# A change to a kernel

A Trainium2 kernel in Tile. Each change is traced through the code before it is run; then its result is given, and at the end why.

## The inputs

From the reference program:

~~~python
D_MODEL = 1024
BATCH = 1
SEQ = 1024
DEPTH = 1
CTX_LEN = 256
GRID_W = 64
D_MIX = D_MODEL
W_A = D_MIX // 4
W_B = D_MIX // 4
W_C = D_MIX // 4
W_D = D_MIX - W_A - W_B - W_C
MLSTM_HEADS = 4
MLSTM_HD = W_A // MLSTM_HEADS
MLSTM_CHUNK = 64
SGU_GROUPS = 4
SGU_GD = W_B // SGU_GROUPS
SGU_CHUNK = 128
CONV_WIDTH = 31
CONV_PAD = CONV_WIDTH // 2
S5_P = 16
S5_GROUPS = W_D // S5_P
S5_N = 64
D_FF = -(-8 * D_MODEL // (3 * 256)) * 256
ALPHA = (2 * DEPTH) ** 0.25
BETA = (8 * DEPTH) ** -0.25
LN_EPS = 1e-5
OFF_B = 4 * W_A + 4 * MLSTM_HEADS
OFF_C = OFF_B + 2 * W_B
OFF_D = OFF_C + 2 * W_C
P_IN = OFF_D + W_D
_first_inputs = first_inputs
_narrow_inputs = first_inputs
CHUNK = 64
Q_BLOCK = 128
PLE_DIM = 256
EPS = 1e-6
ROPE_THETA = 500000.0
RET_HEADS = 8
RET_DK = 64
RET_DV = 64
RET_THETA = 10000.0
RET_W = RET_HEADS * RET_DV
DSA_HEADS = 8
DSA_HEAD_DIM = 64
DSA_ROPE = DSA_HEAD_DIM // 4
DSA_NOPE = DSA_HEAD_DIM - DSA_ROPE
DSA_LATENT = 128
DSA_VDIM = 64
TOPK_MAX = 256
def setup_inputs(seed=0):
    out = dict(first_inputs(seed))
    for name, value in second_inputs(seed + 1).items():
        if name != "x":
            out[name + "_2"] = value
    return out
def setup_inputs(seed=0):
    import zlib
    import numpy as np
    out = dict(_drawn_inputs(seed))
    spreads = {}
    factors = {'s5_glu_b': 8.0,
     'norm_mix_2': 7.404,
     'ret_norm_2': 8.0,
     'kv_norm_2': 8.0,
     'w_uk_2': 5.832,
     'norm_ple_2': 64.0,
     'p_2': 3.643,
     'w_ple_gate_2': 5.474,
     'w_ple_proj_2': 3.646}
    for name, (base, spread) in spreads.items():
        noise = np.random.default_rng([zlib.crc32(name.encode()), seed]).standard_normal(out[name].shape)
        drawn = base * np.exp(spread * noise) if base else spread * noise
        out[name] = jnp.asarray(drawn.astype(out[name].dtype))
    for name, factor in factors.items():
        out[name] = (out[name] * factor).astype(out[name].dtype)
    return out
~~~

## The kernel

This version passes the check below. Parts that the changes do not touch are left out, as marked.

~~~python
import heapq
import math
import numpy as np
from contextlib import ExitStack
from itertools import chain
import concourse.bass as bass
import concourse.tile as tile
from concourse import mybir
F32 = mybir.dt.float32
F32R = mybir.dt.float32r
I32 = mybir.dt.int32
AF = mybir.ActivationFunctionType
# ... lines 13 to 19 left out
DFF = 2816
# ... lines 21 to 59 left out
def dap(t, off, ap):
    return bass.AP(tensor=t.tensor, offset=t.offset + off, ap=ap)
def pipe(items, background=None):
    items = iter(items)
    open_ = []
    more = True
    while more or open_:
        g = next(items, None)
        if g is None:
            more = False
        else:
            open_.append(g)
        open_ = [g for g in open_ if next(g, None) is not None]
        if background is not None:
            background()
def steps(n):
    for _ in range(n):
        yield 1
def rounds(items, dt):
    items = iter(items)
    open_ = []
    more = True
    while more or open_:
        g = next(items, None)
        if g is None:
            more = False
        else:
            open_.append(g)
        open_ = [g for g in open_ if next(g, None) is not None]
        yield dt
def merge(*streams):
    h = [(t, i, g) for i, (t, g) in enumerate(streams)]
    heapq.heapify(h)
    while h:
        t, i, g = heapq.heappop(h)
        dt = next(g, None)
        if dt is not None:
            heapq.heappush(h, (t + dt, i, g))
# ... lines 98 to 104 stand in the diff
        self.sm = es.enter_context(tc.tile_pool(name="sm", bufs=4))
        self.mm = es.enter_context(tc.tile_pool(name="mm", bufs=4, space=PSUM))
# ... lines 107 to 112 stand in the diff
        if len(shape) == 2:
            return t
        nm = "abcd"[:len(shape) - 1]
        return t.rearrange(f"p ({' '.join(nm)}) -> p {' '.join(nm)}", **dict(zip(nm, shape[1:])))
    def wpage(self, name, dt=F32R, shape=[128, 1024]):
        return self.page(name, dt, shape)
    def ctile(self, shape, name, dt=F32):
        return self.const.tile(shape, dt, name=name)
    def colvec(self, dst, src, off, n):
        self.nc.sync.dma_start(dst, dap(src, off, [[1, 128], [128, n // 128]]))
# ... lines 123 to 125 left out
    def bcast(self, dst, src, off, n):
        self.nc.sync.dma_start(dst, dap(src, off, [[0, 128], [1, n]]))
    def wload(self, src_ap, shape, scale=None):
        raw = self.raw(shape)
        self.nc.sync.dma_start(raw, src_ap)
        hi = self.wpage("whi", shape=shape)
        lo = self.wpage("wlo", shape=shape)
        self.split(hi, lo, raw, scale)
        return hi, lo
    def raw(self, shape=[128, 1024]):
        return self.view(self.rp.tile([128, 1024], F32, name="raw", tag="raw"), shape)
    def split(self, hi, lo, raw, scale=None):
        nc = self.nc
        if scale is None:
            nc.scalar.activation(hi, raw, AF.Copy)
            nc.vector.tensor_tensor(lo, raw, hi, op=ALU.subtract)
        else:
            nc.scalar.activation(hi, raw, AF.Copy, scale=scale)
            nc.vector.scalar_tensor_tensor(lo, raw, scale, hi, op0=ALU.mult, op1=ALU.subtract)
    def gemm(self, ps, pairs):
        nc = self.nc
        n = len(pairs)
        for k, ((ah, al), (bh, bl)) in enumerate(pairs):
            nc.tensor.matmul(ps, ah, bh, start=k == 0, stop=False)
            nc.tensor.matmul(ps, ah, bl, start=False, stop=False)
            nc.tensor.matmul(ps, al, bh, start=False, stop=k == n - 1)
    def gemm_steps(self, ps, pairs, c, first=False):
        nc = self.nc
        n = len(pairs)
        for k, ((ah, al), (bh, bl)) in enumerate(pairs):
            if k % c == 0 and not (first and k == 0):
                yield 1
            nc.tensor.matmul(ps, ah, bh, start=k == 0, stop=False)
            nc.tensor.matmul(ps, ah, bl, start=False, stop=False)
            nc.tensor.matmul(ps, al, bh, start=False, stop=k == n - 1)
# ... lines 161 to 168 left out
    def ln_stats(self, v):
        nc = self.nc
        W = v.shape[1]
        n = -(-W // 512)
        st = self.sm.tile([128, n, 6], F32, name="ln_st")
        for i in range(n):
            nc.vector.bn_stats(st[:, i, :], v[:, i * (W // n):(i + 1) * (W // n)])
        mv = self.sm.tile([128, 2], F32, name="ln_mv")
        nc.vector.bn_aggr(mv, st)
# ... lines 178 to 197 left out
def wo_load(k, w_out, wo):
    nc, page = k.nc, k.page
    mn = k.col('mlstm_norm_w')
    for kk in range(8):
        raw = k.raw()
        nc.sync.dma_start(raw, dap(w_out, kk * 131072, [[1024, 128], [1, 1024]]))
        hl = page("whi", F32R), page("wlo", F32R)
        k.split(*hl, raw, mn[:, kk:kk + 1] if kk < 2 else None)
        wo.append(hl)
        yield 4
class Front:
    def __init__(self, k, y_s, mod_s, x, wo, w_fi, have, act, res, res2):
        self.k, self.y_s, self.mod_s, self.x, self.wo, self.w_fi, self.have, self.act, self.res, self.res2 = k, y_s, mod_s, x, wo, w_fi, have, act, res, res2
        self.B, self.acc, self.hf = {n: [] for n in ('11', '21', '22', 't1', 't2', 't3', 't4')}, {}, []
    def setup(self):
# ... lines 213 to 216 left out
        self.s1, self.t1 = s1, t1 = cols[:, 2], cols[:, 3]
        nc.vector.scalar_tensor_tensor(s1, cols[:, 0], 1.0, k.col('ln1_w'), op0=ALU.add, op1=ALU.mult)
        nc.vector.scalar_tensor_tensor(t1, cols[:, 0], 1.0, k.col('ln1_b'), op0=ALU.add, op1=ALU.mult)
        nc.vector.tensor_add(t1, t1, cols[:, 1])
        self.g1b = k.page("g1b")
        k.bcast(self.g1b, mod_s, 2048, 1024)
    def items(self):
        while len(self.wo) < 8 or not self.have.issuperset(('mod', 'sgu', 'conv', 's5', ('y', 3))):
            yield iter(())
        self.setup()
        for t in YT:
            while ('y', t) not in self.have:
                yield iter(())
            yield self.tile_in(t)
        for _ in range(WF):
            yield iter(())
        self.ffn = Ffn(self.k, self.B, self.w_fi, self.act)
        yield self.ffn.first()
    def tile_in(self, t):
        k, nc, page, wo = self.k, self.k.nc, self.k.page, self.wo
# ... lines 237 to 241 left out
        for g in range(2):
            pt = k.ax.tile([128, 512], F32, name="ax")
# ... lines 244 to 246 left out
            nc.vector.tensor_tensor(yl[:, g * 512:g * 512 + 512], pt, yh[:, g * 512:g * 512 + 512], op=ALU.subtract)
# ... lines 248 to 250 left out
        for _ in range(WA):
            yield 1
        for g in range(2):
            ps = k.mm.tile([128, 512], F32, name="mm")
            cs = slice(g * 512, g * 512 + 512)
            pairs = [((yh[:, i * 128:i * 128 + 128], yl[:, i * 128:i * 128 + 128]), (wo[i][0][:, cs], wo[i][1][:, cs])) for i in range(8)]
            if t == YT[-1]:
                yield from k.gemm_steps(ps, pairs, GS, g == 0)
            else:
                k.gemm(ps, pairs)
# ... lines 261 to 263 left out
        for _ in range(WB):
# ... lines 265 to 277 left out
        pt = k.ax.tile([128, 512], F32, name="ax")
# ... lines 279 to 281 left out
    def low_half(self):
        k, nc, page, s1, t1 = self.k, self.k.nc, self.k.page, self.s1, self.t1
        for i in range(8):
            if i and i % HC == 0:
                yield 1
            if i % 2 == 0:
                ph = [page(f"h{c}{i}", F32R, [128, 2, 512]) for c in "hl"]
                hf = page(f"hf{i}", shape=[128, 2, 512])
            hi, lo, f = ph[0][:, i % 2], ph[1][:, i % 2], hf[:, i % 2]
            pt = self.turned(0, i)
            nc.scalar.activation(hi, pt, AF.Identity, scale=s1[:, i:i + 1], bias=t1[:, i:i + 1])
            if i in HTA:
                nc.scalar.activation(f, pt, AF.Identity, scale=s1[:, i:i + 1], bias=t1[:, i:i + 1])
            else:
                nc.vector.tensor_scalar(f, pt, s1[:, i:i + 1], t1[:, i:i + 1], op0=ALU.mult, op1=ALU.add)
            (nc.vector if i % 2 else nc.gpsimd).tensor_tensor(lo, f, hi, op=ALU.subtract)
            self.B['11' if i < 4 else '21'].append((hi, lo))
            self.hf.append(f)
    def high_half(self):
        k, nc, page, s1, t1, hf, B = self.k, self.k.nc, self.k.page, self.s1, self.t1, self.hf, self.B
        fs, sp = [], {}
        def split(n, i, x):
            if i % 2 == 0:
                sp[n] = [page(f"{n}{c}{i}", F32R, [128, 2, 512]) for c in "hl"]
            hi, lo = (x[:, i % 2] for x in sp[n])
            nc.scalar.activation(hi, x, AF.Copy)
            nc.vector.tensor_tensor(lo, x, hi, op=ALU.subtract)
            B[n].append((hi, lo))
        for i in range(4):
            if i:
                yield 1
            f = page(f"hg{i}", shape=[128, 2, 512])
            fs.append(f)
            for q in range(2):
                c = slice(i + 4 * q, i + 4 * q + 1)
                nc.scalar.activation(f[:, q], self.turned(1, i + 4 * q), AF.Identity, scale=s1[:, c], bias=t1[:, c])
            nc.vector.tensor_tensor(hf[i], f[:, 0], hf[i], op=ALU.subtract)
            split('t1', i, hf[i])
# ... lines 320 to 371 stand in the diff
        return ps
    def one(self, j):
        k, nc = self.k, self.k.nc
        self.o[j] = e = k.page("fe", shape=[128, 2, 512])
        nc.scalar.activation(e[:, 1], self.prod(j, '11', '11', k.mm), AF.Copy)
        yield 1
        nc.vector.tensor_tensor(e[:, 0], self.prod(j, '12', '21', k.mm), e[:, 1], op=ALU.add)
        nc.scalar.activation(e[:, 0], e[:, 0], AF.Silu)
# ... lines 380 to 388 stand in the diff
        nc.vector.tensor_tensor(e[:, 1], self.prod(j, 's4', '22', k.ax), u[:, 1], op=ALU.add)
        nc.scalar.activation(e[:, 1], e[:, 1], AF.Silu)
        yield 1
        ps = self.prod(j, 's3', 't3', k.ax)
        nc.vector.tensor_tensor(u[:, 1], ps, u[:, 1], op=ALU.add)
        nc.vector.tensor_tensor(u[:, 0], ps, u[:, 0], op=ALU.add)
        nc.vector.tensor_tensor(e[:, 1], u[:, 1], e[:, 1], op=ALU.mult)
    def four(self, j):
        k, nc = self.k, self.k.nc
        e, u = self.o.pop(j)
        nc.vector.tensor_tensor(u[:, 0], self.prod(j, '22', 't4', k.mm), u[:, 0], op=ALU.add)
        nc.vector.tensor_tensor(e[:, 0], u[:, 0], e[:, 0], op=ALU.mult)
        e = e.rearrange("p a b -> p (a b)")
# ... lines 402 to 442 stand in the diff
    nc, page, acc, res, res2, act = k.nc, k.page, {}, front.res, front.res2, front.act
    front.acc.clear()
    keep, g2 = front.ffn.keep, []
    def residual():
        aw, ab = page("aw"), page("ab")
        for p, w in ((aw, ln1_w), (ab, ln1_b)):
            k.bcast(p, w, 0, 1024)
            nc.gpsimd.tensor_scalar(p, p, ALPHA, None, op0=ALU.mult)
        yield 1
# ... lines 452 to 499 stand in the diff
            pass
        acts, wf = nxt
# ... lines 502 to 509 stand in the diff
            b2b = page("b2b")
            k.bcast(b2b, ln2_b, 0, 1024)
            pre_sink()
        else:
            ahead = load(FBLOCKS[n + 1])
            nxt = next(ahead)
        def item(t):
            v = acc[t]
# ... lines 518 to 520 left out
                ps = k.ax.tile([128, 512], F32, name="ax")
                k.gemm(ps, [((a[0][:, ts], a[1][:, ts]), (w[0][:, cs], w[1][:, cs])) for a, w in zip(acts, wf)])
                nc.vector.tensor_tensor(v[:, cs], ps, v[:, cs], op=ALU.add)
            if last:
# ... lines 525 to 532 left out
                (nc.vector if t in B2D else nc.gpsimd).tensor_tensor(v, v, b2b, op=ALU.add)
                nc.sync.dma_start(dap(x2_s, t * 131072, [[1024, 128], [1, 1024]]), v)
                yield from steps(BB)
                yield from sink(t, v, xT)
        items = (item(t) for t in range(8))
        if last:
            pipe(chain(items, after()), background)
        else:
# ... lines 541 to 548 stand in the diff
MAGIC = 12582912.0
TWO_PI = 2.0 * math.pi
def pi_split(scale):
    v = TWO_PI * scale
    e = math.floor(math.log2(v))
    q = 2.0 ** (e - 7)
    c1 = math.floor(v / q) * q
    q2 = 2.0 ** (e - 16)
# ... lines 557 to 572 left out
def host_c():
    f = np.float32
    S, H = 1024, 8
# ... lines 576 to 592 left out
class StageC:
    def __init__(self, k, es, out, I, S):
        self.out, self.done, self.x3, self.yT, self.bg, self.bgr = out, set(), {}, {}, None, 0
# ... lines 596 to 602 left out
    def begin(self):
# ... lines 604 to 607 left out
        self.sc = {}
        for ts in ((3,), (4, 2), (5, 1), (6, 0), (7,)):
            p = k.page(f"score{ts[0]}")
            o = 0
            for t in ts:
                self.sc[t] = p[:, o:o + 128 * (t + 1)]
# ... lines 614 to 642 left out
        eng2.tensor_tensor(ov, a, b, op=ALU.add)
    def load_w0(self):
        self.w0, self.w0l = self.wblock_start(0)
        for _ in range(NW0):
            next(self.w0l)
    def presplit(self):
        k, nc, w = self.k, self.k.nc, self.I['w_in']
        for b, (c0, n) in enumerate(WBLOCKS):
# ... lines 651 to 668 stand in the diff
        k, I = self.k, self.I
        return (I['w_out'], k.col('ret_norm_2'), 4), (I['w_gate'], k.col('norm_ple_2'), 8)
    def wlate_at(self, m, kk, i):
        return dap(self.S['wlp'], ((m * 2 + i) * 8 + kk) * 131072, [[1024, 128], [1, 1024]])
    def wsplit_at(self, b, kk, i, n):
        return dap(self.S['wsp'], (i * 28 + b * 4 + kk // 2) * 131072, [[1024, 128], [1, 2 * n]])
    def wblock_start(self, b):
        out = []
        return out, self.wblock_load(b, out)
    def wblock_load(self, b, out):
        k, nc, n = self.k, self.k.nc, WBLOCKS[b][1]
        for kk in range(0, 8, 2):
            hl = [k.wpage(nm, shape=[128, 2, n]) for nm in ("whi", "wlo")]
            for i, x in enumerate(hl):
                nc.sync.dma_start(x.rearrange("p a b -> p (a b)").bitcast(F32), self.wsplit_at(b, kk, i, n))
            for j in range(2):
                out.append((hl[0][:, j], hl[1][:, j]))
# ... lines 686 to 704 left out
    def transposed(self, x, sb=None):
# ... lines 706 to 708 left out
        for g in range(2):
            pt = k.ax.tile([128, 4, 128], F32, name="ax")
            for i in range(4):
                nc.tensor.transpose(pt[:, i], x[:, g * 512 + i * 128:g * 512 + i * 128 + 128], k.ident)
            if sb is not None:
# ... lines 714 to 721 left out
            nc.vector.tensor_tensor(l[:, g * 4:g * 4 + 4], pt, h[:, g * 4:g * 4 + 4], op=ALU.subtract)
# ... lines 723 to 725 left out
        ps = k.mm.tile([128, n], F32, name="mm")
# ... lines 727 to 729 left out
    def block0(self, t):
        k, nc = self.k, self.k.nc
        for _ in self.w0l:
            pass
        ps = self.proj(t, self.w0, 440)
        B = k.page("b0")
        b, sq, scr = B[:, :440], B[:, 440:568], B[:, 696:1024]
        ikd = B[:, 568:696].rearrange("p (a b) -> p a b", a=4)
        nc.scalar.activation(b, ps, AF.Copy, scale=self.rr[:, t:t + 1])
# ... lines 739 to 741 left out
        nc.scalar.activation(sq, b[:, :128], AF.Square, accum_out=ms)
# ... lines 743 to 756 left out
        pt = k.ax.tile([128, 3, 128], F32, name="ax")
# ... lines 758 to 763 left out
        nc.vector.tensor_tensor(pe[32:48, ts], pt[:16, 1], pe[0:16, ts], op=ALU.subtract)
        ks = self.ks
        nc.scalar.activation(ks[:, ts], pt[:, 2], AF.Copy)
        for q in (32, 96):
            nc.vector.tensor_tensor(ks[q:q + 32, ts], pt[q:q + 32, 2], ks[q:q + 32, ts], op=ALU.subtract)
        if t < 2:
            return
        for g in range(2):
            pq = k.ax.tile([128, 4, 128], F32, name="ax")
# ... lines 773 to 776 left out
            nc.vector.tensor_tensor(qs[64:, gs], pq[64:], qs[64:, gs], op=ALU.subtract)
        yield from steps(BF)
        w = 128 * (t + 1)
        sc = self.sc[t]
        rel = k.page("rel", F32, [128, 2, 512])
        for s0 in range(0, w, 512):
            s1 = min(w, s0 + 512)
            for h in range(8):
                ps = k.ax.tile([128, 512], F32, name="ax")
                nc.tensor.matmul(ps[:, :s1 - s0], qs[:, h], ks[:, s0:s1], start=True, stop=True)
                re = rel[:, h % 2, :s1 - s0]
                nc.scalar.activation(re, ps[:, :s1 - s0], AF.Relu, scale=32.0 ** -0.5)
                if h == 0:
                    nc.vector.tensor_scalar(sc[:, s0:s1], re, wi[:, 0:1], None, op0=ALU.mult)
                else:
                    nc.vector.scalar_tensor_tensor(sc[:, s0:s1], re, wi[:, h:h + 1], sc[:, s0:s1], op0=ALU.mult, op1=ALU.add)
        nc.vector.memset(sc[:64, w - 64:], -1.0e38)
# ... lines 794 to 796 left out
    def search(self):
        k, nc = self.k, self.k.nc
        n_sel = 256
        for t in range(2):
            nc.gpsimd.memset(self.sc[t], 0.0)
            nc.gpsimd.memset(self.sc[t][:64, t * 128 + 64:], BIG)
# ... lines 803 to 807 left out
        for j, t in enumerate(tl):
# ... lines 809 to 813 left out
        def count(cand, cnt):
            for j, t in enumerate(tl):
                x = self.sc[t]
# ... lines 817 to 847 left out
    def masks(self):
        k, nc, n_sel, th = self.k, self.k.nc, 256, self.th
        for j, t in enumerate(range(2, 8)):
            x = self.sc[t]
# ... lines 852 to 876 left out
            nc.vector.scalar_tensor_tensor(x, a[:, :w], OFF, x, op0=ALU.mult, op1=ALU.subtract)
            self.done.add(('mask', t))
            yield 1
    def blocks(self):
        defs = [self.dsa_q, self.dsa_g]
        defs += [lambda W, pr=pr: self.retention_pair(pr, W) for pr in range(4)]
        W, ld = self.W0
        for i, f in enumerate(defs):
            for _ in ld:
                pass
# ... lines 887 to 890 left out
            for t, it in enumerate(f(cur)):
                yield it
                if t == PRE and i + 1 < len(defs):
                    W, ld = self.wblock_start(i + 2)
                    next(ld)
                    next(ld)
# ... lines 897 to 915 left out
    def retention_pair(self, pr, W):
# ... lines 917 to 922 left out
        def item(t):
            ps = self.proj(t, W, 512)
            A = k.page("rA")
            qk = A[:, :256].rearrange("p (h d) -> p h d", h=4)
            v = A[:, 768:896]
            kz = A[:, 896:1024].rearrange("p (h d) -> p h d", h=2)
            qt = A[:, 256:512].rearrange("p (a s) -> p a s", a=2)
            ptm = A[:, 512:768].rearrange("p (a s) -> p a s", a=2)
            self.rotary(qk, ps[:, :256].rearrange("p (h d) -> p h d", h=4), t, 4, 0, 32, A[:, 256:768], nc.gpsimd)
# ... lines 932 to 944 left out
            for h in range(2):
                hs = slice(h * 64, h * 64 + 64)
                st = k.ax.tile([128, 128], F32, name="ax")
                nc.tensor.matmul(st, qt[hs, 1], qt[hs, 0], start=True, stop=True)
                nc.vector.tensor_tensor(ptm[:, h], st, dm[:, h], op=ALU.mult)
            yield 1
            po = k.ax.tile([128, 2, 64], F32, name="ax")
# ... lines 952 to 956 left out
            if t < 7:
                pn = k.ax.tile([128, 128], F32, name="ax")
                nc.tensor.matmul(pn, A[:, 896:1024], v, start=True, stop=True)
# ... lines 960 to 965 left out
        def last():
            yield from item(7)
            if pr == 3:
                self.wl = self.weights()
                for _ in range(NWL):
# ... lines 971 to 973 left out
        yield last()
    def retention_finish(self, pr, o, sg):
# ... lines 976 to 980 left out
        nc.vector.tensor_tensor(ov, ov, mu[:, :, None].to_broadcast([128, 16, 64]), op=ALU.subtract)
        yield 1
        sq = k.page("rsq")
        nc.scalar.activation(sq, o, AF.Square)
        va = k.sm.tile([128, 16], F32, name="gva", bufs=2)
        nc.vector.tensor_reduce(va, sq.rearrange("p (n d) -> p n d", d=64), axis=AX.X, op=ALU.add)
# ... lines 987 to 991 left out
    def dsa_q(self, W):
        k, nc = self.k, self.k.nc
        r8 = self.r8
        def item(t):
            ps = self.proj(t, W, 512)
            A = k.page("dq")
            q = A[:, :512].rearrange("p (a b) -> p a b", a=8)
            nc.scalar.activation(q.rearrange("p a b -> p (a b)"), ps, AF.Copy, scale=r8[:, t:t + 1])
            self.rotary(q[:, :, :16], q[:, :, :16], t, 8, 32, 8, A[:, 512:], nc.gpsimd)
# ... lines 1001 to 1012 left out
    def keys(self):
# ... lines 1014 to 1016 left out
        def prep():
# ... lines 1018 to 1021 left out
            rv = k.raw([128, 512])
# ... lines 1023 to 1027 left out
            k.split(*X['u'], ue)
            vp = k.page("vhl", dt=F32R)
            X['v'] = vp[:, :512], vp[:, 512:]
            k.split(*X['v'], rv)
            X['c'] = k.page("cTh", dt=F32R), k.page("cTl", dt=F32R)
            k.split(*X['c'], self.cT)
        def key(h):
# ... lines 1035 to 1037 left out
            for g in range(2):
# ... lines 1039 to 1042 left out
                nc.vector.tensor_tensor(K_[64:, gs], ps[64:], K_[64:, gs], op=ALU.subtract)
            nc.sync.dma_start(K_[0:16].bitcast(F32), self.peT[0:16].bitcast(F32))
            nc.sync.dma_start(K_[64:80].bitcast(F32), self.peT[32:48].bitcast(F32))
            self.KS.append(K_)
        def value(t):
# ... lines 1048 to 1050 left out
            for j in range(2):
# ... lines 1052 to 1055 left out
                self.V.append(vp[:, j])
# ... lines 1057 to 1061 left out
    def queries(self, t):
# ... lines 1063 to 1073 left out
        for g in range(2):
            pq = k.ax.tile([128, 4, 128], F32, name="ax")
# ... lines 1076 to 1079 left out
            nc.vector.tensor_tensor(ql[:, gs], pq, qh[:, gs], op=ALU.subtract)
        yield dg, qh, ql
    def attention(self):
# ... lines 1083 to 1087 left out
        for t in range(8):
            while t >= 2 and ('mask', t) not in self.done:
# ... lines 1090 to 1093 left out
            for h in range(8):
# ... lines 1095 to 1099 left out
                for _ in range(LW.count(h) if t == 0 else LOADS.get((t, h), 0)):
# ... lines 1101 to 1106 left out
        for _ in wl:
            pass
# ... lines 1109 to 1114 left out
    def weights(self):
        k, nc = self.k, self.k.nc
        self.wo, self.wg = [], []
        for m, dst in enumerate((self.wo, self.wg)):
            for kk in range(8):
                hl = k.wpage("whi"), k.wpage("wlo")
                for i, x in enumerate(hl):
                    nc.sync.dma_start(x.bitcast(F32), self.wlate_at(m, kk, i))
                dst.append(hl)
                yield None
    def out_part(self, t, src, w0, base, dst):
        k, nc = self.k, self.k.nc
        while src == 'dsa' and (src, t) not in self.done:
# ... lines 1128 to 1130 left out
        if src == 'ret':
            y = k.page("yo", shape=[128, 512])
            nc.sync.dma_start(y, dap(self.S[src], t * 65536, [[512, 128], [1, 512]]))
        for _ in range(OA):
            yield 1
        if src == 'ret':
            hl = k.page("yohl", F32R, [128, 2, 4, 128])
            pt = k.ax.tile([128, 4, 128], F32, name="ax")
            for i in range(4):
                nc.tensor.transpose(pt[:, i], y[:, i * 128:i * 128 + 128], k.ident)
            nc.scalar.activation(hl[:, 0], pt, AF.Copy)
            nc.vector.tensor_tensor(hl[:, 1], pt, hl[:, 0], op=ALU.subtract)
            for _ in range(OB):
                yield 1
        else:
            hl = self.yT.pop(t)
        while len(self.wo) < w0 + 4:
            yield 1
        for g in range(2):
            cs = slice(g * 512, g * 512 + 512)
            ps = k.mm.tile([128, 512], F32, name="mm")
            k.gemm(ps, [((hl[:, 0, i], hl[:, 1, i]), (self.wo[w0 + i][0][:, cs], self.wo[w0 + i][1][:, cs])) for i in range(4)])
            nc.vector.tensor_tensor(x[:, cs], ps, x[:, cs], op=ALU.add)
        if dst == 'x3' and t >= KEEP:
            self.x3[t] = x
        else:
            nc.sync.dma_start(dap(self.S[dst], t * 131072, [[1024, 128], [1, 1024]]), x)
        self.done.add((dst, t))
# ... lines 1159 to 1162 left out
    def head(self, t, h, dg, qh, ql, den, po, pts):
# ... lines 1164 to 1168 left out
        for c in range(nch):
# ... lines 1170 to 1174 left out
            nc.vector.tensor_tensor_reduce(L[:, s], ps[:, :n], self.sc[t][:, s], 1.0, 3.0e38 if c == 0 else mx[:, 0:1],
                                           op0=ALU.add, op1=ALU.min, accum_out=mx[:, c:c + 1])
        nc.scalar.activation(L[:, :w], L[:, :w], AF.Exp, scale=-1.0, bias=mx[:, nch - 1:nch], accum_out=den[:, h:h + 1])
        for _ in range(HA if t < 4 else HB):
# ... lines 1179 to 1182 left out
            pt = k.ax.tile([128, 4, 128], F32, name="ax")
# ... lines 1184 to 1191 left out
        pts.append(PT)
        if h % AVB < AVB - 1:
            return
        if h == AVB - 1:
            po.append(k.ax.tile([128, 4, 128], F32, name="ax"))
# ... lines 1197 to 1202 left out
        if h == 7:
# ... lines 1204 to 1209 left out
            gt = k.ax.tile([128, 4, 128], F32, name="ax")
# ... lines 1211 to 1215 left out
            hl = k.page("yohl", F32R, [128, 2, 4, 128])
            nc.scalar.activation(hl[:, 0], gT, AF.Copy)
            nc.vector.tensor_tensor(hl[:, 1], gT, hl[:, 0], op=ALU.subtract)
            self.yT[t] = hl
            self.done.add(('dsa', t))
    def final(self, t):
        k, nc, wg, out = self.k, self.k.nc, self.wg, self.out
        while ('x3', t) not in self.done:
# ... lines 1224 to 1258 left out
    def background(self):
# ... lines 1260 to 1262 left out
        if self.bg is not None:
            for _ in range(self.bgn):
                next(self.bg, None)
class StageA:
    def __init__(self, k, I, S):
        self.k, self.I, self.S = k, I, S
    def ple_load(self):
        k, nc, I = self.k, self.k.nc, self.I
        self.wple = [k.wload(dap(I['w_ple'], kk * 131072, [[1024, 128], [1, 1024]]), [128, 1024]) for kk in range(2)]
        self.pT = [k.wload(dap(I['p_t'], kk * 131072, [[1024, 128], [1, 1024]]), [128, 1024]) for kk in range(2)]
    def ple(self, t):
        k, nc, W, P = self.k, self.k.nc, self.wple, self.pT
# ... lines 1275 to 1293 left out
        for kk in range(0, 8, 2):
# ... lines 1295 to 1301 left out
        for kk in range(8):
# ... lines 1303 to 1305 left out
        pt = k.ax.tile([128, 4, 2], F32, name="ax")
# ... lines 1307 to 1329 left out
                ps = k.ax.tile([128, 512], F32, name="ax")
# ... lines 1331 to 1355 left out
        nc.scalar.activation(hi, pt, AF.Identity, scale=s, bias=b)
# ... lines 1357 to 1376 left out
    def wz(self, ranges, out, ahead=False):
# ... lines 1378 to 1380 left out
        ld = []
        for kk in range(0, 8, c):
            m = min(c, 8 - kk)
            raw = k.raw([128, m, w])
# ... lines 1385 to 1396 left out
    def wsplit(self, raw, m, w, out):
        k = self.k
        hi = k.wpage("whi", shape=[128, m, w])
        lo = k.wpage("wlo", shape=[128, m, w])
        k.split(hi, lo, raw)
        out += [(hi[:, j], lo[:, j]) for j in range(m)]
    def z_blocks(self):
# ... lines 1404 to 1409 left out
        W = []
        ld = self.wz(blocks[0][1], W, True)
        yield next(ld)
        for i, (f, _) in enumerate(blocks):
# ... lines 1414 to 1418 left out
            ld = self.wz(blocks[i + 1][1], W) if i + 1 < len(blocks) else iter(())
# ... lines 1420 to 1424 left out
    def za(self, t, W, c0, n, ps=None):
# ... lines 1426 to 1438 left out
        ps = k.mm.tile([128, 512], F32, name="mm")
# ... lines 1440 to 1464 left out
        for hf in range(2):
# ... lines 1466 to 1477 left out
        for hf in range(2):
# ... lines 1479 to 1487 left out
    def z_conv(self, c, W):
        k, nc = self.k, self.k.nc
        for t in range(0, 8, 2):
# ... lines 1491 to 1495 left out
            G = k.page("csg", shape=[128, 2, 256])
# ... lines 1497 to 1502 left out
    def z_g(self, W):
# ... lines 1504 to 1506 left out
        R = self.R = k.page("mrows")
        gz = R[:, 0:160].rearrange("p (t c) -> p t c", t=10)
        GI, GF = R[:, 256:384], R[:, 384:512]
# ... lines 1510 to 1557 left out
    def gates(self, GI, GF):
        k, nc, S = self.k, self.k.nc, self.S
        R = self.R
        B = k.page("mrow2")
        pt = k.ax.tile([128, 2, 128], F32, name="ax")
# ... lines 1563 to 1565 left out
        g, cm, G, sc = B[:, 512:640], B[:, 640:768], B[:, 768:896], B[:, 896:1024]
# ... lines 1567 to 1572 left out
        lo, hi = slice(0, 64), slice(64, 128)
# ... lines 1574 to 1582 left out
        pr = k.ax.tile([128, 2, 128], F32, name="ax")
# ... lines 1584 to 1598 left out
        one = k.ident[0:1, 0:1]
        pc = k.ax.tile([128, 512], F32, name="ax")
# ... lines 1601 to 1614 left out
        nc.vector.tensor_tensor(sc, b, G, op=ALU.add)
        nc.vector.tensor_scalar(sc, sc, -88.0, None, op0=ALU.max)
        nc.scalar.activation(ep, sc, AF.Exp, scale=-1.0)
        nc.scalar.activation(ew, g, AF.Exp, bias=mc[:, 2:3])
        pt = k.ax.tile([128, 4, 128], F32, name="ax")
# ... lines 1620 to 1631 left out
    def mlstm_step(self, j, d):
# ... lines 1633 to 1652 left out
            pk = k.ax.tile([128, 2, 128], F32, name="ax")
# ... lines 1654 to 1658 left out
        if j >= 2:
            Dr = D.rearrange("p (c r) t -> p r c t", r=2)
            st = [k.mm.tile([128, 2, 128], F32, name="mm") for _ in range(2)]
# ... lines 1662 to 1669 left out
            pi = k.ax.tile([128, 260], F32, name="ax")
            for c in range(2):
                nc.tensor.matmul(pi[:, c * 130:c * 130 + 130], self.qT[c][:, ts], ct[d][:, c], start=True, stop=True)
        if j < 9:
            pu = k.ax.tile([128, 2, 256], F32, name="ax")
            for c in range(2):
                nc.tensor.matmul(pu[:, c, :130], ke[:, c * 128:c * 128 + 128], v[:, c * 130:c * 130 + 130], start=True, stop=True)
            for c in range(2):
                for r in range(2):
                    hs, es = slice(r * 64, r * 64 + 64), slice(r * 65, r * 65 + 65)
                    nc.vector.scalar_tensor_tensor(ct[d][hs, c, es], ct[d][hs, c, es], self.dk[hs, d, j, c:c + 1], pu[hs, c, es], op0=ALU.mult, op1=ALU.add)
        if j >= 2:
            pn = k.ax.tile([128, 260], F32, name="ax")
# ... lines 1683 to 1697 left out
    def mlstm_read(self, n):
        k, nc, S = self.k, self.k.nc, self.S
        st = 7 - 2 * n
        A = k.page("mra", shape=[128, 2, 2, 256])
        B = k.page("mrb", shape=[128, 2, 2, 256])
        for d in range(2):
            nc.sync.dma_start(A[:, d], dap(S['h'], d * 262144 + n * 32768, [[256, 128], [32768 * st, 2], [1, 256]]))
        so, sq = B[:, 0], B[:, 1]
# ... lines 1706 to 1727 left out
            ps = k.ax.tile([128, 4, 64], F32, name="ax")
# ... lines 1729 to 1732 left out
    def conv(self):
# ... lines 1734 to 1750 left out
                pt = k.ax.tile([128, 4, 128], F32, name="ax")
# ... lines 1752 to 1758 left out
            ps = k.ax.tile([128, 4, 128], F32, name="ax")
# ... lines 1760 to 1770 left out
        for hf in range(2):
            v = y[hf]
            st = k.sm.tile([128, 4, 6], F32, name="cst", bufs=2)
# ... lines 1774 to 1790 left out
    def s5_setup(self):
# ... lines 1792 to 1850 left out
        ur, ui, l2, fr, fi, w1 = col(), col(), col(), col(), col(), col()
# ... lines 1852 to 1858 left out
        V.tensor_tensor(fr, ur, are, op=ALU.mult)
        V.tensor_tensor(w1, ui, aim, op=ALU.mult)
        V.tensor_tensor(fr, fr, w1, op=ALU.add)
        V.tensor_tensor(fr, fr, l2, op=ALU.mult)
# ... lines 1863 to 1896 left out
        lo, hi = slice(0, 64), slice(64, 128)
# ... lines 1898 to 1901 left out
        pt = k.ax.tile([128, 2, 2, 128], F32, name="ax")
# ... lines 1903 to 1911 left out
        def outer(dst, qd, w, v, neg):
# ... lines 1913 to 1916 left out
            t1, t2 = [T0[:, i * 512:i * 512 + 512].rearrange("p (g t q) -> p g t q", g=4, t=8) for i in range(2)]
            t3, t4 = [T1[:, i * 512:i * 512 + 512].rearrange("p (g t q) -> p g t q", g=4, t=8) for i in range(2)]
# ... lines 1919 to 1936 left out
        sq = S['seq']
        V.tensor_scalar(ncim, cv[1], -1.0, None, op0=ALU.mult)
        pk0 = k.ax.tile([128, 16, 16], F32, name="ax")
# ... lines 1940 to 1951 left out
            pk = k.ax.tile([128, 4, 128], F32, name="ax")
# ... lines 1953 to 1974 left out
                pt = k.ax.tile([128, 4, 128], F32, name="ax")
# ... lines 1976 to 1991 left out
        TT = [x_.rearrange("p (g l) -> p g l", g=16) for x_ in (T0, T1, T2, T3)]
        def emul(o, a, n):
            b = [qp[i][:, :, None].to_broadcast([128, 16, n]) for i in range(2)]
            t1, t2, t3, t4 = [x_[:, :, :n] for x_ in TT]
# ... lines 1996 to 2007 left out
        es = S['s5e']
# ... lines 2009 to 2032 left out
                pl = k.ax.tile([128, 4, 128], F32, name="ax")
                pc = k.ax.tile([128, 4, 32], F32, name="ax")
# ... lines 2035 to 2044 left out
    def s5_groups(self):
        k, nc, S = self.k, self.k.nc, self.S
        py, T = {}, {}
        def load(n):
            q, hf = divmod(n, 2)
            if hf == 0:
                T[q] = k.page("s5T", shape=[128, 848])
                nc.sync.dma_start(T[q], dap(S['seq'], q * 960, [[16, 8], [3840, 16], [1, 848]]))
            LO = k.page("s5LO", shape=[128, 2, 2, 2, 128])
            nc.sync.dma_start(LO.rearrange("p a i g c -> p (a i g c)"), dap(S['s5lo'], (q * 2 + hf) * 131072, [[1024, 128], [1, 1024]]))
            E = k.page("s5E", shape=[128, 2, 2, 192])
            nc.sync.dma_start(E.rearrange("p g i x -> p (g i x)"), dap(S['s5e'], (q * 4 + hf * 2) * 384, [[6144, 128], [1, 768]]))
            return LO, E
        ahead = load(0)
        for n in range(8):
            q, hf = divmod(n, 2)
            LO, E = ahead
            for g2 in range(2):
                g = hf * 2 + g2
                if g2 and n < 7:
                    ahead = load(n + 1)
                yield self.s5_group(q, g, LO[:, 0, :, g2], LO[:, 1, :, g2], T[q][:, g * 240:g * 240 + 128], E[:, g2], py)
    def s5_group(self, q, g, L, O, T, e, py):
        k, nc = self.k, self.k.nc
        u = self.su[q][:, g]
        pv = k.ax.tile([128, 2, 192], F32, name="ax")
        for i in range(2):
            nc.tensor.matmul(pv[:, i], L[:, i], u, start=True, stop=True)
        A = k.page("s5A")
        R = A[:, 0:768].rearrange("p (a i x) -> p a i x", a=2, i=2)
# ... lines 2075 to 2080 left out
        lo, hi = slice(0, 64), slice(64, 128)
# ... lines 2082 to 2086 left out
        sp, d = R[:, :, 1, 32:160], R[:, :, 0, 32:160]
# ... lines 2088 to 2101 left out
        if g == 3:
            pv4 = p.rearrange("p g (t q) -> p g t q", t=8)
            for hf in range(2):
                dst = self.yd[hf][:, :, q * 64:q * 64 + 64].rearrange("p t (g q) -> p g t q", g=4)
                nc.scalar.activation(dst, pv4[:, :, hf * 4:hf * 4 + 4], AF.Gelu_apprx_tanh)
    def s5_glu(self):
# ... lines 2108 to 2113 left out
        def item(hf, tt):
            pt = k.ax.tile([128, 2, 2, 128], F32, name="ax")
# ... lines 2116 to 2118 left out
            G = k.page("glt")
# ... lines 2120 to 2132 left out
        yield from rounds((item(hf, tt) for hf in range(2) for tt in (0, 2)), GR)
# ... lines 2134 to 2162 left out
        yield from rounds((self.ple(t) for t in range(8)), 3)
# ... lines 2164 to 2178 left out
        self.hi, self.lo = [], []
# ... lines 2180 to 2219 left out
def program(tc, I, out):
    with ExitStack() as es:
# ... lines 2222 to 2224 left out
        S = {n: dr.tile(s, F32, name="scr_" + n) for n, s in dict(
# ... lines 2226 to 2252 left out
~~~

## The check

Each version is built for the chip and then run in the instruction-level simulator with its race detector on. The run must end, and the outputs must be finite and agree with the reference within bounds. A version can fail by a data race, a semaphore race, a deadlock, NaN or inf, wrong values, a read of memory that it has not written, or a refusal by the build. The simulator fills memory that was never written with NaN and refuses most reads of bytes that still belong to an earlier tile. Tile gives a tile its slot at its first write; tiles of one tag take their slots in the order in which the code first writes them, while other ready work may be reordered; a deadlock over slots is found when the kernel is built. The race detector takes semaphore waits and drains, with what follows from them, as order. Queue order serves between TensorE's matmuls and transposes, except in the row-tile case below; on another engine it does not order a compute instruction's write after an earlier compute instruction's read, whatever the distance. It also counts as data races, when nothing orders them, two engines on one PSUM bank and 32-partition quadrant, reads included; two matmuls from different row tiles of one tiling mode into one bank and quadrant; and two Pool instructions in which different Q7 cores both read or both write the same 16 partitions, the cores being counted from each operand's start partition. A wait on an engine's compute instruction covers its earlier compute instructions. Most reads of SBUF or PSUM bytes last written under another tensor's name are refused, padding included.

## Change 1, to the kernel above

~~~diff
--- before.py
+++ after.py
@@ -98,7 +98,7 @@
 class K:
     def __init__(self, tc, es):
         self.tc, self.nc = tc, tc.nc
-        self.es = es
+        self.es, self.puts = es, []
         self.const = es.enter_context(tc.tile_pool(name="const", bufs=1))
         self.rp = es.enter_context(tc.tile_pool(name="rp", bufs=NR))
         self.qp = es.enter_context(tc.tile_pool(name="qp", bufs=NQ))
@@ -107,6 +107,12 @@
         self.ax = es.enter_context(tc.tile_pool(name="ax", bufs=4, space=PSUM))
     def page(self, name, dt=F32, shape=[128, 1024]):
         return self.view(self.qp.tile([128, 1024], dt, name=name, tag="q"), shape)
+    def put(self, *pairs):
+        self.puts += pairs
+    def tick(self):
+        for dst, src in self.puts:
+            self.nc.sync.dma_start(dst, src)
+        self.puts = []
     def view(self, t, shape):
         n = math.prod(shape[1:])
         t = t[:shape[0], :n]
@@ -320,52 +326,54 @@
             nc.vector.tensor_tensor(hf[i], f[:, 1], hf[i], op=ALU.subtract)
             split('t2', i, hf[i])
         for i in range(4):
-            nc.gpsimd.tensor_tensor(hf[i + 4], hf[i + 4], hf[i], op=ALU.subtract)
-            split('t4', i, hf[i + 4])
-        for i in range(4):
             yield 1
             split('22', i, fs[i][:, 1])
         for i in range(4):
-            yield 1
             nc.gpsimd.tensor_tensor(fs[i][:, 0], fs[i][:, 1], fs[i][:, 0], op=ALU.subtract)
+        for i in range(4):
+            yield 1
             split('t3', i, fs[i][:, 0])
+        for i in range(4):
+            nc.gpsimd.tensor_tensor(hf[i + 4], hf[i + 4], hf[i], op=ALU.subtract)
+        for i in range(4):
+            yield 1
+            split('t4', i, hf[i + 4])
         hf.clear()
 class Ffn:
     def __init__(self, k, B, w_fi, act):
-        self.k, self.B, self.w_fi, self.act, self.w, self.o, self.keep = k, B, w_fi, act, {}, {}, {}
-    def load(self, j):
-        k, nc = self.k, self.k.nc
-        raw = []
-        for i in range(2):
-            r = k.raw([128, 8, 128])
-            nc.sync.dma_start(r, dap(self.w_fi, (i * (DFF // 128) + j) * 131072, [[1024, 128], [128, 8], [1, 128]]))
-            raw.append(r)
-        (a11, a12), (a21, a22) = [(r[:, 0:4], r[:, 4:8]) for r in raw]
-        self.w[j] = w = {}
-        def split(n, x):
-            p = k.wpage("fw", shape=[128, 2, 4, 128])
-            k.split(p[:, 0], p[:, 1], x)
-            w[n] = p[:, 0], p[:, 1]
-        split('11', a11)
-        split('12', a12)
-        yield 1
+        self.k, self.B, self.w_fi, self.act, self.w, self.o, self.keep, self.raw = k, B, w_fi, act, {}, {}, {}, {}
+    def fetch(self, j, i, page=None):
+        nc = self.k.nc
+        r = self.raw[j, i] = (page or self.k.raw)(*(() if page is None else ("fr",)), shape=[128, 8, 128])
+        nc.sync.dma_start(r, dap(self.w_fi, (i * (DFF // 128) + j) * 131072, [[1024, 128], [128, 8], [1, 128]]))
+    def split(self, j, n, x):
+        p = self.k.wpage("fw", shape=[128, 2, 4, 128])
+        self.k.split(p[:, 0], p[:, 1], x)
+        self.w[j, n] = p[:, 0], p[:, 1]
+    def gates(self, j):
+        r = self.raw[j, 0]
+        self.split(j, '11', r[:, 0:4])
+        self.split(j, '12', r[:, 4:8])
+    def sums(self, j):
+        k, nc = self.k, self.k.nc
+        (a11, a12), (a21, a22) = [(r[:, 0:4], r[:, 4:8]) for r in (self.raw.pop((j, 0)), self.raw.pop((j, 1)))]
         sp = k.page("fsa", shape=[128, 2, 4, 128])
         sq = k.page("fsb", shape=[128, 2, 4, 128])
         nc.gpsimd.tensor_tensor(sp[:, 0], a21, a22, op=ALU.add)
         nc.gpsimd.tensor_tensor(sp[:, 1], sp[:, 0], a11, op=ALU.subtract)
-        split('s1', sp[:, 0])
-        split('s2', sp[:, 1])
-        yield 1
+        nc.gpsimd.tensor_tensor(sq[:, 1], a11, a21, op=ALU.subtract)
         nc.gpsimd.tensor_tensor(sq[:, 0], a12, sp[:, 1], op=ALU.subtract)
-        nc.gpsimd.tensor_tensor(sq[:, 1], a11, a21, op=ALU.subtract)
-        split('s4', sq[:, 0])
-        yield 1
-        split('s3', sq[:, 1])
-        split('22', a22)
+        self.split(j, 's1', sp[:, 0])
+        self.split(j, 's2', sp[:, 1])
+        yield 1
+        self.split(j, 's3', sq[:, 1])
+        self.split(j, '22', a22)
+        yield 1
+        self.split(j, 's4', sq[:, 0])
     def prod(self, j, a, b, pool):
         k, nc = self.k, self.k.nc
         ps = pool.tile([128, 512], F32, name="mm" if pool is k.mm else "ax")
-        a, B = self.w[j].pop(a), self.B[b]
+        a, B = self.w.pop((j, a)), self.B[b]
         k.gemm(ps, [((a[0][:, i], a[1][:, i]), B[i]) for i in range(4)])
         if j == DFF // 128 - 1:
             B.clear()
@@ -380,9 +388,10 @@
     def two(self, j):
         k, nc = self.k, self.k.nc
         e, u = self.o[j] = self.o[j], k.page("fu", shape=[128, 2, 512])
+        ps = self.prod(j, 's1', 't1', k.ax)
+        yield 1
         nc.vector.tensor_tensor(u[:, 0], self.prod(j, 's2', 't2', k.ax), e[:, 1], op=ALU.add)
-        yield 1
-        nc.vector.tensor_tensor(u[:, 1], self.prod(j, 's1', 't1', k.ax), u[:, 0], op=ALU.add)
+        nc.vector.tensor_tensor(u[:, 1], ps, u[:, 0], op=ALU.add)
     def three(self, j):
         k, nc = self.k, self.k.nc
         e, u = self.o[j]
@@ -402,41 +411,55 @@
         if j in KEPT:
             self.keep[j] = e
         else:
-            nc.sync.dma_start(dap(self.act, j * 131072, [[1024, 128], [1, 1024]]), e)
-        del self.w[j]
+            k.put((dap(self.act, j * 131072, [[1024, 128], [1, 1024]]), e))
     def first(self):
-        self.ld = [self.load(0), self.load(1), self.load(2)]
-        next(self.ld[0])
-        next(self.ld[1])
-        yield 1
+        for j in range(AHEAD):
+            self.fetch(j, 0, self.k.page)
+        self.fetch(0, 1, self.k.page)
+        yield 1
+        self.gates(0)
+        self.gates(1)
         while len(self.B['21']) < 4:
             yield 1
-        for j in range(2):
+        sums = self.sums(0)
+        for j in range(AHEAD):
             yield from self.one(j)
-            yield 1
-            for _ in self.ld[j]:
-                pass
+            if j + 2 < AHEAD:
+                self.gates(j + 2)
+            else:
+                next(sums, None)
+            yield 1
+        for _ in sums:
+            yield 1
+        self.fetch(1, 1, self.k.page)
     def rest(self):
         n = DFF // 128
-        ld = self.ld[2]
         for j in range(n):
+            nxt, new = j + 1 < n, AHEAD <= j + 1 < n
+            if new:
+                self.gates(j + 1)
+            sums = self.sums(j + 1) if nxt else iter(())
             for _ in self.two(j):
-                next(ld, None)
+                pass
+            next(sums, None)
             yield j, 0
             if j:
                 self.four(j - 1)
-            next(ld, None)
+            next(sums, None)
+            yield j, 1
             for _ in self.three(j):
-                next(ld, None)
-            for _ in ld:
                 pass
-            ld = self.load(j + 3) if j + 3 < n else iter(())
-            next(ld, None)
-            if j + 2 < n:
-                for _ in self.one(j + 2):
+            next(sums, None)
+            yield j, 2
+            for i in range(2):
+                if j + 2 < n and (j + 2, i) not in self.raw:
+                    self.fetch(j + 2, i)
+            if new:
+                for _ in self.one(j + 1):
                     pass
-            yield j, 1
+            yield j, 3
         self.four(n - 1)
+AHEAD = 3
 KEPT = (19, 20, 21)
 FBLOCKS = ((19, 20), (21, 0, 1), (2, 3, 4), (5, 6, 7), (8, 9, 10), (11, 12, 13), (14, 15, 16), (17, 18))
 def stage_b(k, front, mod_s, ln1_w, ln1_b, w_fo, ln2_w, ln2_b, x2_s, sink, early, pre_sink, after, background, spare):
@@ -452,48 +475,54 @@
         for t in range(8):
             r = page("resid")
             nc.sync.dma_start(r, dap(res, t * 131072, [[1024, 128], [1, 1024]]))
+            yield 1
             nc.vector.tensor_tensor(r, r, aw, op=ALU.mult)
             nc.gpsimd.tensor_tensor(r, r, ab, op=ALU.add)
-            nc.sync.dma_start(dap(res2, t * 131072, [[1024, 128], [1, 1024]]), r)
+            k.put((dap(res2, t * 131072, [[1024, 128], [1, 1024]]), r))
             yield 1
     def load(blk):
-        A, W = [], []
+        A, W, last = [], [], None
+        def done():
+            m, j, raw = last
+            if m:
+                nc.gpsimd.tensor_tensor(raw, raw, g2[0], op=ALU.mult)
+            hl = (page("whi", F32R), page("wlo", F32R)) if m else (page("ah", F32R), page("al", F32R))
+            k.split(*hl, raw)
+            (W if m else A).append(hl)
         yield A, W
         for j in blk:
-            if j in keep:
-                e = keep.pop(j)
-                hl = page("ah", F32R), page("al", F32R)
-                k.split(*hl, e)
-                A.append(hl)
-            else:
-                A.append(k.wload(dap(act, j * 131072, [[1024, 128], [1, 1024]]), [128, 1024]))
-            yield 1
-            raw = k.raw()
-            nc.sync.dma_start(raw, dap(w_fo, j * 131072, [[1024, 128], [1, 1024]]))
-            nc.gpsimd.tensor_tensor(raw, raw, g2[0], op=ALU.mult)
-            hl = page("whi", F32R), page("wlo", F32R)
-            k.split(*hl, raw)
-            W.append(hl)
-            yield 1
+            for m in range(2):
+                if j in keep and not m:
+                    hl = page("ah", F32R), page("al", F32R)
+                    k.split(*hl, keep.pop(j))
+                    A.append(hl)
+                    continue
+                raw = k.raw()
+                nc.sync.dma_start(raw, dap((act, w_fo)[m], j * 131072, [[1024, 128], [1, 1024]]))
+                if last is not None:
+                    done()
+                last = m, j, raw
+                yield 1
+        done()
     rs = residual()
     ahead = load(FBLOCKS[0])
     for j, st in front.ffn.rest():
-        if st == 0 and 2 <= j < 18:
-            for _ in range(1 + j % 2):
-                next(spare, None)
-        if st == 1 and j >= 2:
+        k.tick()
+        if 2 <= j < 21 and (st < 2 or j % 2):
+            next(spare, None)
+        if 1 <= j < 19 and st in (0, 2):
             next(rs, None)
         if (j, st) == (18, 1):
             g2.append(page("g2b"))
             k.bcast(g2[0], mod_s, 5120, 1024)
-        if (j, st) == (19, 1):
-            for t in range(8):
+        if (j, st) == (20, 3):
+            nxt = next(ahead)
+        if (j, st) in ((20, 3), (21, 1), (21, 2)):
+            next(ahead, None)
+        if j == 21 and st < 2:
+            for t in range(st * 4, st * 4 + 4):
                 acc[t] = page(f"acc{t}")
                 nc.sync.dma_start(acc[t], dap(res2, t * 131072, [[1024, 128], [1, 1024]]))
-        if (j, st) == (21, 0):
-            nxt = next(ahead)
-            next(ahead)
-            next(ahead)
     for n, blk in enumerate(FBLOCKS):
         last = n == len(FBLOCKS) - 1
         for _ in ahead:
@@ -502,8 +531,10 @@
         if n == 5:
             early()
         if last:
+            k.tick()
             for _ in spare:
-                pass
+                k.tick()
+            k.tick()
             w2c = k.col('ln2_w'), k.col('ln2_b')
             w2b = page("w2b")
             k.bcast(w2b, ln2_w, 0, 1024)
@@ -541,8 +572,9 @@
             for t in range(8):
                 for _ in next(items):
                     pass
+                k.tick()
                 next(ahead, None)
-                if t % 3 == 1:
+                if t % 3:
                     next(spare, None)
 BIG = 1.0e30
 OFF = 2.0 ** 100
@@ -651,18 +683,21 @@
             for kk in range(0, 8, 2):
                 raw = k.raw([128, 2, n])
                 nc.sync.dma_start(raw, dap(w, kk * 128 * 3512 + c0, [[3512, 128], [128 * 3512, 2], [1, n]]))
+                yield None
                 hi = k.wpage("phi", shape=[128, 2, n])
                 lo = k.wpage("plo", shape=[128, 2, n])
                 for j in range(2):
                     k.split(hi[:, j], lo[:, j], raw[:, j], self.nm[:, kk + j:kk + j + 1])
-                for i, x in enumerate((hi, lo)):
-                    nc.sync.dma_start(self.wsplit_at(b, kk, i, n), x.rearrange("p a b -> p (a b)").bitcast(F32))
+                k.put(*((self.wsplit_at(b, kk, i, n), x.rearrange("p a b -> p (a b)").bitcast(F32)) for i, x in enumerate((hi, lo))))
                 yield None
         for m, (w, sc, n) in enumerate(self.late):
             for kk in range(8):
-                hl = k.wload(dap(w, kk * 131072, [[1024, 128], [1, 1024]]), [128, 1024], sc[:, kk:kk + 1] if kk < n else None)
-                for i, x in enumerate(hl):
-                    nc.sync.dma_start(self.wlate_at(m, kk, i), x.bitcast(F32))
+                raw = k.raw()
+                nc.sync.dma_start(raw, dap(w, kk * 131072, [[1024, 128], [1, 1024]]))
+                yield None
+                hl = k.wpage("phi"), k.wpage("plo")
+                k.split(*hl, raw, sc[:, kk:kk + 1] if kk < n else None)
+                k.put(*((self.wlate_at(m, kk, i), x.bitcast(F32)) for i, x in enumerate(hl)))
                 yield None
     @property
     def late(self):
~~~

### Trace

1. The hunks, in order.
   - `K` gains `puts`, `put` and `tick`: stores are queued and issued on the sync queue later.
   - `high_half` now makes its splits in the order 22, t3, t4, with extra yields (tag q).
   - `Ffn.load` is split into `fetch`, `split`, `gates` and `sums`. Weights are keyed `(j, name)`, and some raws become pages "fr".
   - `prod` pops `(j, a)`. `two` takes the s1 product first (ax banks).
   - `four` queues its store to `act`. `first` and `rest` are rescheduled with `AHEAD = 3`.
   - `residual` queues its store to `res2`. `load` runs one raw behind.
   - The calls to spare, rs and ahead in `stage_b` move, and ticks are added.
   - `presplit` yields after each raw load, uses phi/plo, and queues its stores.

2. `high_half`: does moving t4 behind 22 and t3 change any operand? t4 is `hf[i+4] - hf[i]`. The last printed write of `hf[i]` is `f[:, 1] - hf[i]`, before split t2. The 22 and t3 blocks write only `fs[i][:, 0]` and the split pages. Split 22 reads `fs[i][:, 1]`, which nothing overwrites. t3 is `fs1 - fs0`, as before. The values hold. `hf.clear()` is still last, after every split.

3. Page peak there. Each split name takes 4 pages (hi and lo for i = 0 and 2). '11' and '21' hold 8, t1 and t2 hold 8, hf 4 and fs 4. Adding 22 and t3 gives 32. When t4 comes, fs can be free: 28 for B plus hf 4 is 32. The former order reached 8+8+4 (t4)+4 (22)+4 (t3)+4 (fs) = 32. The peak is equal. NQ is left out.

4. `first`, by hand. `fetch(0..2, 0, page)` calls `page("fr", shape=[128, 8, 128])`, and the view holds 1024 elements. `fetch(0, 1, page)` follows. `gates(0)` and `gates(1)` read `raw[0,0]` and `raw[1,0]`, both fetched. Trip j=0: `one(0)` pops (0,'11') and (0,'12'); `gates(2)` reads `raw[2,0]`. Trip j=1: `one(1)`, then `next(sums)` pops raw (0,0) and (0,1) and makes s1 and s2. Trip j=2: `one(2)`, then s3 and 22. `for _ in sums` makes s4. Then `fetch(1, 1)`. All five sets of j=0 exist.

5. `rest`. j=0: `sums(1)` finds (1,0) and (1,1), and its three `next` calls give s1/s2, then s3/22, then s4. At the end (2,0) is present, so only (2,1) is fetched. j=1: `sums(2)`; both raws of 3 are fetched. j=2: `new` is 3 <= 3 < 22, so `gates(3)` reads raw (3,0) before `sums(3)` pops it, since a generator body starts only at its first `next`; then `one(3)`. j=20: `gates(21)`, `sums(21)`, no fetch, `one(21)`. j=21: `sums` is empty, `four(20)` and later `four(21)`. Could a key be missing? Three pops s4 and s3, four pops 22, two pops s1 and s2, all made in an earlier trip or in `first`. None is missing.

6. `B.clear()` at j=21: '11' and '21' go in `one(21)`, t1 and t2 in `two`, 22 and t3 in `three`, t4 in `four`. Each B name is used once per j, and `one(21)` is the last `one`. No early clear.

7. `sums` arithmetic: sp0 = a21+a22, sp1 = sp0-a11, sq1 = a11-a21, sq0 = a12-sp1. These are the former formulas. All are SBUF operands on Pool, with no PSUM. The two Pool operations that read `sp` cover the same partitions with the same start, so each Q7 core reads what it wrote.

8. `two`: one ax bank holds s1·t1 while s2·t2 fills another; two of four slots. `rest` drains `two` with `pass`, so nothing else takes ax meanwhile. u1 = s1t1 + (s2t2 + e1), as before. Each bank's reader is VectorE only, after the product's matmuls.

9. Deferred stores: can a DRAM read be issued before its store? `act`: `four(18)` runs in trip 19 and puts; the tick comes at yield (19,1). `act` reads start with block (21,0,1), after `rest` has ended. 19, 20 and 21 stay in `keep`. After `four(21)` nothing is queued for `act`. Closed.

10. `res2`: `residual` yields 1 + 2·8 = 17 times. `next(rs)` runs for j = 1..18 at st 0 and 2, that is 36 times, so row 7 is put around trip 9 and ticked at the next yield. The `acc` loads are at (21,0) and (21,1). Closed. `r` itself is not written again after its put.

11. `load(FBLOCKS[0])`: at (20,3), `nxt`, then j=19: `keep` holds 19 since `four(19)` ran before (20,1); raw W19. At (21,1) `four(20)` has run, so `keep.pop(20)` works; raw W20, then `done()` splits W19. At (21,2) the final `done()`. `g2` was appended at (18,1). A = 19, 20 and W = 19, 20. Block (21,0,1): A21 from `keep`, then raw W21, raw A0 then `done` W21, raw W0 then `done` A0, and so on: both lists stay in order. The final `done()` runs under `next(ahead, None)` in the loop over `t`.

12. Raw slots. After trip j the two raws of j+2 are held, and spare may hold one: three. During a block, `load` holds its last and its new raw, and spare one: three. The former version held two per `load` plus a transient one of spare. NR is left out; the printed need is no larger.

13. Page slots at j=21. Formerly 8 acc pages came at (19,1) beside a full B of 28. Now at (21,1): B 12, e/u 2, weights about 3, acc 8, ah/al 4, whi/wlo 2, g2b 1: about 32. Mid trip: B 28, e/u about 3 to 5, weights 6, gates 2, aw/ab/resid 3, phi/plo 2, about 45. The old `one(j + 2)` and `load(j + 3)` held one e and more fw pages besides. At the end of `first`: 32 + fe 3 + fw 5 + fr 3 = 43, against 32 + 2 + 10 = 44. Could a sync-queue load wait on a slot whose store stands behind it? Queued pages number at most about four and leave at the next tick, and the other holdings shrank. The printed lines show no excess.

14. `presplit`: each put is followed by a yield. In the last block `k.tick()`, then `for _ in spare: k.tick()`, then `k.tick()` flush everything before `pre_sink()` and the `wsp`/`wlp` reads of the sinks. `hi` and `lo` are fully written by the splits before the put. What `early` reads is left out, but spare could also be unfinished there before.

15. Forecast. No fault was reached. The riskiest new access is the read back of queued DRAM stores, `wsp`/`wlp` above all, closed by the `k.tick()` after each spare step ahead of `pre_sink()`. The residual risk is a slot deadlock, since NQ and NR are left out. The version is expected to pass.

Verdict before the run: it passes the check (chance of passing: 80 in 100).

### Result

The version passed the check. It also gave the right result on a Trainium2 chip.

## Why change 1 passed

A near version produced NaN or inf:

~~~text
NonfiniteError: scr_act_102 has 131072 nan elements, 100%
~~~

From that version to this one:

~~~diff
--- before.py
+++ after.py
@@ -518,5 +518,5 @@
         if (j, st) == (20, 3):
             nxt = next(ahead)
-        if (j, st) in ((20, 3), (21, 0), (21, 1)):
+        if (j, st) in ((20, 3), (21, 1), (21, 2)):
             next(ahead, None)
         if j == 21 and st < 2:
~~~

The narrowest place is the hand-over of block 20 through `keep`. Since `KEPT = (19, 20, 21)`, `four(20)` puts its page in `self.keep` and never queues a store to `act`. `load` decides at run of the generator: `if j in keep and not m:` takes the page, otherwise it loads `(act, w_fo)[m]` at `j * 131072`.

In `rest`, trip 21 first does `yield j, 0`, then `self.four(j - 1)`, then `yield j, 1`. So `keep[20]` exists at (21, 1) but not at (21, 0). The line `if (j, st) in ((20, 3), (21, 1), (21, 2)):` makes the step for 20 run after `four(20)`. Block 19 is safe at (20, 3), because `four(19)` ran before (20, 1). Block 21 comes with a later `load`, after `rest` has ended.

The near version stepped at (21, 0). There 20 was not in `keep`, so the load read block 20 of `act`, which nothing writes. The message fits: 131072 elements are 128 by 1024, one block, all NaN. The message gives no index, but the two versions differ only in this step, and the only read of `act` that the near version adds is block 20. The rule comes from the code (a kept block has no DRAM copy) and from the check (unwritten memory is NaN).

The trace in hindsight. The forecast was right. Step 11 decided it: at (21,1) "`four(20)` has run, so `keep.pop(20)` works", which is exactly what the near version lacked at (21,0). Step 9 added that 19, 20 and 21 stay in `keep`. One count in step 13 is false: formerly the 8 acc pages did not come at (19,1) beside a full B of 28. The old `rest` ran `one(21)` in trip 19 before `yield j, 1`, and `prod` at j = 21 clears '11' and '21', so B held 20 pages there. The slip makes the former load look larger than it was, so it does not show that the new version needs no more. Recounted: 17 yields against 36 calls for `rs`, row 7 at trip 9, B at 12 pages by (21,1). Step 15 ranked the `wsp`/`wlp` read back above this hand-over, although one tick's difference breaks the latter. Steps 3, 12 and 13 rested on `NQ` and `NR`, which are left out, and step 13's mid-trip 45 and "about four" queued pages were estimates. The build's success settles the slot doubt, and the run settles step 14's open question about `early`.

To carry over. When a generator that picks between a kept SBUF page and a DRAM copy is stepped at new points of another generator, check for each step that the producer has already entered the page, because a kept block here has no DRAM copy to fall back on.
